# A change to a kernel

A Trainium2 kernel in Tile. Each change is traced through the code before it is run; then its result is given, and at the end why.

## The inputs

From the reference program:

~~~python
D_MODEL = 1024
BATCH = 1
SEQ = 256
DEPTH = 2
RWKV_HEADS = 8
RWKV_HEAD_DIM = 64
RWKV_WIDTH = RWKV_HEADS * RWKV_HEAD_DIM
DECAY_LORA = 64
ICLR_LORA = 64
GATE_LORA = 128
RWKV_GN_EPS = 64e-5
RWKV_COLS = 3 * RWKV_WIDTH + DECAY_LORA + ICLR_LORA + GATE_LORA
RWKV_SPLITS = (RWKV_WIDTH, 2 * RWKV_WIDTH, 3 * RWKV_WIDTH, 3 * RWKV_WIDTH + DECAY_LORA, 3 * RWKV_WIDTH + DECAY_LORA + ICLR_LORA)
NSA_Q_HEADS = 8
NSA_KV_HEADS = 2
NSA_GROUP = NSA_Q_HEADS // NSA_KV_HEADS
NSA_HEAD_DIM = 64
NSA_WIDTH = NSA_Q_HEADS * NSA_HEAD_DIM
CMP_STRIDE = 16
CMP_BLOCK = 2 * CMP_STRIDE
CMP_HIDDEN = 256
SEL_BLOCK = 64
SEL_TOPK = 16
WINDOW = 512
Q_BLOCK = 128
FORCE_SCORE = 1e4
NEG_INF = -1e30
ROPE_THETA = 500000.0
ROPE_DIM = NSA_HEAD_DIM // 4
KV_COLS = 6 * NSA_KV_HEADS * NSA_HEAD_DIM
NSA_GATE_COLS = 3 * NSA_Q_HEADS
MERGE_COLS = 2 * D_MODEL
IN_COLS = RWKV_COLS + NSA_WIDTH + KV_COLS + NSA_GATE_COLS + MERGE_COLS
N_EXPERTS = 16
N_GROUPS = 4
TOP_K = 2
D_EXPERT = 512
~~~

The reference program's inputs, by name, type and shape:

~~~text
x: float32 [1, 256, 1024]
c: float32 [1, 1024]
w_ada: float32 [2, 1024, 6144]
b_ada: float32 [2, 6144]
norm_g: float32 [2, 2, 1024]
w_in: float32 [2, 1024, 5144]
b_in: float32 [2, 5144]
rwkv_mu: float32 [2, 1792]
rwkv_w0: float32 [2, 512]
rwkv_w2: float32 [2, 64, 512]
rwkv_a0: float32 [2, 512]
rwkv_a2: float32 [2, 64, 512]
rwkv_g2: float32 [2, 128, 512]
rwkv_k_k: float32 [2, 512]
rwkv_k_a: float32 [2, 512]
rwkv_r_k: float32 [2, 8, 64]
rwkv_gn_g: float32 [2, 512]
rwkv_gn_b: float32 [2, 512]
qk_norm_g: float32 [2, 4, 64]
cmp_pos: float32 [2, 2, 32, 64]
cmp_w1: float32 [2, 2, 2048, 256]
cmp_w2: float32 [2, 2, 256, 64]
w_up_rwkv: float32 [2, 512, 1024]
w_up_nsa: float32 [2, 512, 1024]
w_out: float32 [2, 1024, 1024]
router_w: float32 [1024, 16]
router_b: float32 [16]
exp_w_gate: float32 [2, 16, 1024, 512]
exp_w_up: float32 [2, 16, 1024, 512]
exp_w_down: float32 [2, 16, 512, 1024]
~~~

## The kernel

This version passes the check below. Parts that the changes do not touch are left out, as marked.

~~~python
import itertools
import math
from contextlib import ExitStack, contextmanager
import numpy as np
import concourse.bass as bass
import concourse.tile as tile
from concourse import mybir
from concourse._compat import with_exitstack
F32 = mybir.dt.float32
F32R = mybir.dt.float32r
I32 = mybir.dt.int32
AF = mybir.ActivationFunctionType
ALU = mybir.AluOpType
AX = mybir.AxisListType
T = 256
D = 1024
L = 2
NK = D // 128
NE = 16
FIRST = (4, 5, 12, 13)
CAPS = (32,) * 5 + (64,) * 6 + (96,)
UNITS = (((0, 32), (1, 32), (2, 32), (3, 32)), ((11, 96), (4, 32)), ((5, 64), (6, 64)), ((7, 64), (8, 64)), ((9, 64), (10, 64)))
LATER = 0
PW = (1, 2, 4, 12)
STEPS = "x0 p0 x1 p1 a i0 a i1 k c0 a b x2 p2 h0 i2 a c1 x3 h1 p3 i3 a q0 z c2 c3 q1 m4 r"
K = dict(mlo=0, olo=0, at='a', pt='a', ss='v', ch=0, kp='v', bon='p', al='v', ysq='p', ya='p', yc='v', tha='p', ar='p', m='v', rsq='a', rope='p', ps=(2, 2, 2, 1, 1), mab=(0, 0, 0))
MS, MP, MQ = K["mab"]
XB = 4
SQV = 0
DUM = 0
RA_N, RB_N, RC_N, RE_N = 3, 5, 8, 2
NEG = -1e30
TINY = float(np.finfo(np.float32).tiny)
DEC = 0.5 * math.exp(-0.5)
GELU_C = math.sqrt(2.0 / math.pi)
MAGIC = float(0x5F3759DF)
V_ADA, V_NG, V_BIN, V_MU, V_W0, V_A0, V_KK, V_KA, V_RK, V_GNG, V_GNB, V_BM, V_C = (
    0, 48, 64, 78, 92, 96, 100, 104, 108, 112, 116, 120, 136)
NV = 144
C_ID, C_TRI, C_IO, C_LOW, C_KEY = 0, 128, 256, 512, 528
NC = 544
C_B64, C_SM, C_AM, C_CM, C_B8, C_LM, C_BM, C_DJ, C_RM, C_COS, C_SIN, C_CC, C_CS, C_RI, C_ST = (
    0, 128, 384, 640, 768, 896, 1088, 1096, 1104, 1360, 1376, 1392, 1400, 1408, 1410)
NR_ = 1442
R_B, R_G = 0, 1304
NR = 1304 + 256
M_WA, M_G2, M_C2, M_CP, M_WG = 0, 512, 1024, 1280, 1312
NM = 1312 + 192
def _rope(pos):
    inv = np.power(np.float32(500000.0), -np.arange(8, dtype=np.float32) * np.float32(2.0) / np.float32(16))
    ang = pos.astype(np.float32)[:, None] * inv[None, :].astype(np.float32)
    return np.cos(ang).astype(np.float32), np.sin(ang).astype(np.float32)
def _constants():
# ... lines 54 to 85 left out
    c[:32, C_CC:C_CC + 8] = np.tile(co, (2, 1))
    c[:32, C_CS:C_CS + 8] = np.tile(si, (2, 1))
# ... lines 88 to 92 left out
def tile_trunk(ctx: ExitStack, tc: tile.TileContext, a: dict, layers=L, dump=None):
    nc = tc.nc
    ve, ac, po, pe, sp = nc.vector, nc.scalar, nc.gpsimd, nc.tensor, nc.sync
    dump = dump or (lambda *x: None)
    cst = ctx.enter_context(tc.tile_pool(name="cst", bufs=1))
    ringa = ctx.enter_context(tc.tile_pool(name="ringa", bufs=RA_N, reuse_waits="tile"))
    lay = ctx.enter_context(tc.tile_pool(name="lay", bufs=1))
    tn = ctx.enter_context(tc.tile_pool(name="tn", bufs=2))
    phase = {}
    def psum_phase(name, **bufs):
        if phase:
            phase["stack"].close()
        phase["stack"] = ExitStack()
        phase["pool"] = phase["stack"].enter_context(
            tc.tile_pool(name="ps" + name, bufs=2, space=bass.MemoryType.PSUM, reuse_waits="tile"))
        phase["bufs"] = bufs
    def ps(tag):
        return phase["pool"].tile([128, 512], F32, name="ps_" + tag, tag=tag, bufs=phase["bufs"][tag])
    C = cst.tile([128, NC], F32, name="C")
    ac.dma_start(C[:, 0:128], a["cst"][:, 0:128])
    ident = C[:, C_ID:C_ID + 128]
    ones = cst.tile([128, 128], F32, name="ones")
    ve.memset(ones, 1.0)
    part32 = cst.tile([128, 1], F32, name="part32")
    ve.memset(part32, 1.0 / 32)
    mhalf = cst.tile([128, 1], F32, name="mhalf")
    ve.memset(mhalf, -0.5)
    xT = cst.tile([128, NK, T], F32, name="xT")
    rw = cst.tile([128, NK * NE + NE], F32, name="rw")
    @contextmanager
    def later(n):
        tc.cur_priority += n
        yield
        tc.cur_priority -= n
    def load(name, *idx, pool=None):
        w = (pool or ringa).tile([128, 2048], F32, name="w", tag="w")
        src = a[name]
        for i in idx:
            src = src[i]
        sp.dma_start(w, src)
        return w
    def rsqrt_n(x, n, pool, parts=128):
        it = pool.tile([128, n], I32, name="rs_i", tag=f"rs_i{n}", bufs=2)[:parts]
        h = pool.tile([128, n], F32, name="rs_h", tag=f"rs_h{n}", bufs=2)[:parts]
        t = pool.tile([128, n], F32, name="rs_t", tag=f"rs_t{n}", bufs=2)[:parts]
        ve.tensor_scalar(it, x.bitcast(I32), 1, None, op0=ALU.logical_shift_right)
# ... lines 139 to 141 left out
        for i in range(3):
            ve.tensor_mul(t, y, y)
            ve.tensor_mul(t, t, h)
            y2 = pool.tile([128, n], F32, name="rs_y", tag=f"rs_y{n}_{i % 2}", bufs=2)[:parts]
# ... lines 146 to 148 left out
    def rsqrt(x, n, pool, parts=128):
        if n not in PW:
            return rsqrt_n(x, n, pool, parts)
        y = pool.tile([128, n], F32, name="rs", tag=f"rs{n}")[:parts]
        persist["pow"] = po.tensor_tensor(y, x, mhalf[:parts].to_broadcast([parts, n]), op=ALU.pow)
        return y
    ENG = {"p": po, "v": ve, "a": ac}
    def cp(e, out, x):
        if e == "a":
            ac.activation(out, x, AF.Copy)
        else:
            ENG[e].tensor_copy(out, x)
    def sqr(e, out, x):
        if e == "a":
            ac.activation(out, x, AF.Square)
        else:
            ENG[e].tensor_mul(out, x, x)
    def bc(ap, shape):
        return ap.to_broadcast(shape)
    def load_vec(l, e=ac):
        v = lay.tile([128, NV], F32, name="vec", tag="vec", bufs=2)
        e.dma_start(v, a["vec"][l])
        return v
    def ada_begin(v):
        cs = lay.tile([128, NK], F32, name="cs", tag="cs")
        ac.activation(cs, v[:, V_C:V_C + 8], AF.Tanh, scale=0.5)
        ve.tensor_scalar(cs, cs, 0.5, 0.5, op0=ALU.mult, op1=ALU.add)
        ve.tensor_mul(cs, cs, v[:, V_C:V_C + 8])
        return cs
    def ada_piece(l, ci, mod, v, crow, pool):
        for j in range(4):
            w = pool.tile([128, D], F32, name="wa", tag="wa")
            sp.dma_start(w, a["ada"][l, ci, j // 2, :, (j % 2) * D:(j % 2) * D + D])
            o = 4 * ci + j
            ve.tensor_tensor_reduce(w, w, crow, 1.0, 0.0, op0=ALU.mult, op1=ALU.add, accum_out=mod[:, o:o + 1])
        ve.tensor_add(mod[:, ci * 4:ci * 4 + 4], mod[:, ci * 4:ci * 4 + 4], v[:, V_ADA + ci * 4:V_ADA + ci * 4 + 4])
    def sumsq(p, d, sq):
        ac.activation(sq, xT[:, d, :], AF.Square)
        j = 32 * (d % 4)
        pe.matmul(p[j:j + 32, 0:T], lhsT=ones[:, 0:32], rhs=sq, start=(d < 4), stop=(d >= 4), skip_group_check=True)
    def sumsq_end(p, r):
        ac.activation(r, p[:, 0:T], AF.Copy)
        p = ps("tr")
        for tt in range(2):
            pe.matmul(p[:, tt:tt + 1], lhsT=r[:, tt * 128:tt * 128 + 128], rhs=part32, start=True, stop=True)
        return p
    def norm_rs(p):
        ms = tn.tile([128, 2], F32, name="ms", tag="ms")
        ve.tensor_scalar(ms, p[:, 0:2], 1.0 / D, 1e-6, op0=ALU.mult, op1=ALU.add)
        return rsqrt(ms, 2, tn)
    def norm_gain(v, which, mod, sc0):
        G = tn.tile([128, NK], F32, name="ng", tag="ng")
        for i in (0, 4):
            o = V_NG + 8 * which + i
            ve.scalar_tensor_tensor(G[:, i:i + 4], mod[:, sc0 + i:sc0 + i + 4], 1.0, v[:, o:o + 4], op0=ALU.add, op1=ALU.mult)
        return G
    def rs_rows(rs):
        pr = ps("tr")
        for tt in range(2):
            pe.matmul(pr[:, tt * 128:tt * 128 + 128], lhsT=rs[:, tt:tt + 1].to_broadcast([128, 128]), rhs=ident,
                      start=True, stop=True)
        return pr
    def norm_apply(h2, pr, G, mod, sh0, room):
        for k in range(NK):
            t = room[k // 4][:, k % 4]
            sh = mod[:, sh0 + k:sh0 + k + 1]
            ve.scalar_tensor_tensor(t, xT[:, k, :], G[:, k:k + 1], pr[:, 0:T], op0=ALU.mult, op1=ALU.mult)
            ac.activation(h2[0][:, k, :], t, AF.Identity, bias=sh)
            ve.scalar_tensor_tensor(h2[1][:, k, :], t, sh, h2[0][:, k, :].bitcast(F32), op0=ALU.add, op1=ALU.subtract)
    def split(hi, lo, x, e=ve):
        ac.activation(hi, x, AF.Copy)
        e.tensor_sub(lo, x, hi.bitcast(F32))
    def split_w(pool, w, e=ve):
        wh, wl = [pool.tile([128, NK, 128], F32R, name=f"w2{i}", tag=f"w2{i}") for i in range(2)]
        split(wh, wl, w, e)
        return wh, wl
    def mm3(out, w2, x2, ks=range(NK)):
        for j in range(2):
            for k in ks:
                for i in range(2 - j):
                    pe.matmul(out, lhsT=w2[i][:, k, :], rhs=x2[j][:, k, :], start=(k == ks[0] and not (i or j)),
                              stop=(k == ks[-1] and j == 1), skip_group_check=True)
    persist = {}
    psum_phase("A0", **dict(zip(("mm", "tr", "rw", "sq", "rc"), K["ps"])))
    v = load_vec(0, sp)
    sp.dma_start(xT, a["x"])
    cs = ada_begin(v)
    mod = lay.tile([128, 48], F32, name="mod", tag="mod", bufs=2)
    with tc.tile_pool(name="start", bufs=8, reuse_waits="tile") as start:
        csx = start.tile([128, NK, 32], F32, name="csx", tag="csx", bufs=1)
        ve.tensor_copy(csx, bc(cs.unsqueeze(2), [128, NK, 32]))
        x2 = start.tile([128, NK, T], F32, name="x2", tag="x2", bufs=1)
        ac.activation(x2, xT, AF.Square)
        sq = start.tile([128, T], F32, name="sq", tag="sq", bufs=1)
# ... lines 243 to 247 left out
        for ci in (2, 0, 3, 1):
            p = ps("mm")
            for r in range(2):
                w = load("ada0", ci, r, pool=start)
                for j in range(4):
                    pe.matmul(p[32 * j:32 * j + 32, :], lhsT=csx[:, 4 * r + j], rhs=w[:, 512 * j:512 * j + 512],
                              start=(r == 0), stop=(r == 1), skip_group_check=True)
            rows_ = start.tile([128, 512], F32, name="adar", tag="adar", bufs=2)
            ac.activation(rows_, p, AF.Copy)
            p = ps("rw")
            for j in range(4):
                pe.matmul(p[:, j:j + 1], lhsT=rows_[:, 128 * j:128 * j + 128], rhs=part32, start=True, stop=True)
            ve.tensor_add(mod[:, ci * 4:ci * 4 + 4], p[:, 0:4], v[:, V_ADA + ci * 4:V_ADA + ci * 4 + 4])
    persist["mod"], persist["vec"] = mod, v
    ve.tensor_copy(C[0:1, 128:129], mod[0:1, 0:1])
    sp.dma_start(C[:, 128:], a["cst"][:, 128:NC])
    for l in range(layers):
        mod, v = persist["mod"], persist["vec"]
        persist["pow0"] = persist["pow"]
        todo = [(l, ci, mod, v) for ci in range(4, 12)]
        if l + 1 < layers:
            mod2, v2 = lay.tile([128, 48], F32, name="mod", tag="mod", bufs=2), load_vec(l + 1)
            persist["mod"], persist["vec"] = mod2, v2
            todo += [(l + 1, ci, mod2, v2) for ci in range(4)]
        def pair(name, pool):
            return [pool.tile([128, NK, T], F32R, name=f"{name}{i}", tag=f"{name}{i}") for i in range(2)]
        h2 = pair("h2", lay)
        P = ExitStack()
        adp = P.enter_context(tc.tile_pool(name=f"adp{l}", bufs=2, reuse_waits="tile"))
        wk = P.enter_context(tc.tile_pool(name=f"wk{l}", bufs=1, reuse_waits="tile"))
        wsp = P.enter_context(tc.tile_pool(name=f"wsp{l}", bufs=2, reuse_waits="tile"))
        def parts(k, n):
            return [wsp.tile([128, 1024], F32R, name=f"w2{i}", tag=f"w2{i}")[:, 0:k * n].rearrange("p (k n) -> p k n", k=k)
                    for i in range(2)]
        R = lay.tile([128, NR_], F32, name="R", tag="R")
        if l == 0:
            ve.tensor_copy(R[0:1, 0:1], mod[0:1, 4:5])
            sp.dma_start(R, a["cst"][:, NC:])
        row = wk.tile([128, NR], F32, name="row")
        mis = wk.tile([128, NM], F32, name="mis")
# ... lines 288 to 292 left out
        hv = wk.tile([128, 8], F32, name="hv")
        ve.tensor_scalar(hv, v[:, V_W0:V_W0 + 8], 0.5, None, op0=ALU.mult)
        hka = wk.tile([128, 8], F32, name="hka")
        ve.tensor_scalar(hka[:, 0:4], v[:, V_KA:V_KA + 4], 0.5, None, op0=ALU.mult)
        ve.tensor_scalar(hka[:, 4:8], v[:, V_KA:V_KA + 4], -0.5, 1.0, op0=ALU.mult, op1=ALU.add)
        omu = wk.tile([128, 28], F32, name="omu")
        ve.tensor_scalar(omu[:, 0:14], v[:, V_MU:V_MU + 14], -1.0, 1.0, op0=ALU.mult, op1=ALU.add)
        ve.tensor_mul(omu[:, 14:28], omu[:, 0:14], v[:, V_BIN:V_BIN + 14])
        hbm = wk.tile([128, 16], F32, name="hbm")
        ve.tensor_scalar(hbm, v[:, V_BM:V_BM + 16], 0.5, None, op0=ALU.mult)
        yaT = wk.tile([128, 4, T], F32, name="yaT")
        win = persist.pop("win", {})
        def wcol(ci, l=l, win=win):
            if ci not in win:
                win[ci] = load("win", l, ci).rearrange("p (k n) -> p k n", k=4 if 8 <= ci < 12 else NK)
            return win[ci]
        NA = ExitStack()
        nka = NA.enter_context(tc.tile_pool(name=f"nka{l}", bufs=1, reuse_waits="tile", side="right"))
        RP = ExitStack()
        rk3 = RP.enter_context(tc.tile_pool(name=f"ri{l}", bufs=1, reuse_waits="tile", side="right"))
        rk2 = RP.enter_context(tc.tile_pool(name=f"rk{l}", bufs=1, reuse_waits="tile", side="right"))
        RQ = ExitStack()
        rk1 = RQ.enter_context(tc.tile_pool(name=f"rp{l}", bufs=1, reuse_waits="tile"))
        def rt(shape, name, bufs=1, dt=F32):
            return (rk3 if name in ("Xs", "TT", "Tm", "Al") else rk2).tile([128] + shape, dt, name=name, tag=name, bufs=bufs)
        def rp(shape, name, bufs=1, dt=F32):
            return rk1.tile([128] + shape, dt, name=name, tag=name, bufs=bufs)
        norm_apply(h2, persist["pr"], norm_gain(v, 0, mod, 8), mod, 0, [rt([4, 256], "SC", 2) for _ in range(2)])
        def proj(col, j, out):
            ci, o = col
            w = wcol(ci)
            p = ps("mm")
            w2 = parts(NK, 128)
# ... lines 326 to 338 left out
        crow = lay.tile([128, D], F32, name="crow", tag="crow")
# ... lines 340 to 346 left out
        TL = rp([T], "TL")
# ... lines 348 to 352 left out
        ac.activation(sgl, x13, AF.Tanh, scale=0.5)
        ve.tensor_scalar(sgl, sgl, 0.5, 0.5, op0=ALU.mult, op1=ALU.add)
# ... lines 355 to 366 left out
        def channels(p):
            cols = [((2 + 3 * p + i) // 2, 128 * ((2 + 3 * p + i) % 2)) for i in range(3)]
            xr, xk, xv = rp([T], "xr", XB), rp([T], "xk", XB), rp([T], "xv", XB)
            proj(cols[0], p, xr)
            proj(cols[1], 4 + p, xk)
            proj(cols[2], 8 + p, xv)
            xs[p] = xr, xk, xv
        def prep(p):
# ... lines 375 to 389 left out
            GP = rt([4, 65], "GP", 2)
# ... lines 391 to 420 left out
            BK = rp([4, 128], "BK", 1)
# ... lines 422 to 424 left out
            AR, AT, RB = ARs[p % 2], ATs[p % 2], RBs[p % 2]
# ... lines 426 to 441 left out
            SC = rt([4, 256], "SC", 2)
# ... lines 443 to 455 left out
            UV = rt([4, 128], "UV", 2)
# ... lines 457 to 466 left out
        def inverse(p, AR, AT, RB, SC, UV, bkt, GP, gT, bon):
            heads = [slice(64 * h, 64 * h + 64) for h in range(2)]
            def products(p, x, y):
                for c in range(4):
                    for s in heads:
                        pe.matmul(p[s, c * 64:c * 64 + 64], lhsT=x[s, c, :], rhs=y(s, c), start=True, stop=True,
                                  skip_group_check=True)
                return p[:, 0:256].rearrange("p (c n) -> p c n", c=4)
            def turned(x):
                p = products(ps("rw"), x, lambda s, c: ident[s, s])
                y = rt([4, 64], "Tm", 2)
                ac.activation(y, p, AF.Copy)
                return y
# ... lines 480 to 489 left out
            AB = rt([8, 4, 8], "AB", 1)
            ac.activation(AB.rearrange("p s c t -> p (s c t)"), pab[:, 0:256], AF.Copy)
            X = rt([4, 8], "X", 2)
# ... lines 493 to 497 left out
            TT = rt([4, 64], "TT", 2)
# ... lines 499 to 501 left out
            for li in range(3):
# ... lines 503 to 510 left out
                TT = TTn
# ... lines 512 to 514 left out
        def chain(p, TTd, AR, AT, RB, SC, UV, bkt, GP, gT, bon):
            S = None
            pRY, pUS = ps("sq"), ps("rc")
            pR, pY = pRY[:, 0:256], pRY[:, 256:512]
            for c in range(4):
# ... lines 520 to 561 left out
                if c < 3:
                    S = Sn
# ... lines 564 to 587 left out
        def ada_step():
            if todo:
                ada_piece(*todo.pop(0), crow, adp)
        merged = iter(range(16))
        def merges(n):
            for j in itertools.islice(merged, n):
                w = wcol(12 + j // 2)
                p = ps("mm")
                w2 = parts(NK, 128)
                split(*w2, w[:, :, 128 * (j % 2):128 * (j % 2) + 128])
                mm3(p[:, 0:T], w2, h2)
                ac.activation(mth[:, j, :], p[:, 0:T], AF.Tanh, scale=0.5, bias=hbm[:, j:j + 1])
        def nt(shape, name, bufs=1, dt=F32, pool=None):
            return (pool or nka).tile([128] + shape, dt, name=name, tag=name, bufs=bufs)
        QK = nt([2, 12, 64], "QK")
        KC = nt([2, 256], "KC")
        VS = nt([2, 2, 128], "VS")
        GT = nt([2, 24], "GT")
        def tok(p, w2, k0, kn, n):
            for tt in range(2):
                for k in range(k0, k0 + kn):
                    for i, j in ((0, 0), (1, 0), (0, 1)):
                        pe.matmul(p[tt][:, 0:n], lhsT=h2[j][:, k, tt * 128:tt * 128 + 128], rhs=w2[i][:, k - k0, :],
                                  start=(k == 0 and not (i or j)), stop=(k == NK - 1 and j == 1), skip_group_check=True)
        def rows2(o, n):
            return row[:, o:o + n].unsqueeze(1).to_broadcast([128, 2, n])
# ... lines 614 to 616 left out
        KCZ = nt([2, 32], "KCZ")
        VC = nt([4, 64], "VC")
# ... lines 619 to 638 left out
        def compressed():
            p = [ps("mm") for _ in range(2)]
            for k0, kn in ((0, 3), (3, 3), (6, 2)):
                w2 = parts(kn, 280)
                split(w2[0][:, :, 0:256], w2[1][:, :, 0:256], wcol(7)[:, k0:k0 + kn])
                split(w2[0][:, :, 256:280], w2[1][:, :, 256:280], wgt[:, k0:k0 + kn])
                tok(p, w2, k0, kn, 280)
            for tt in range(2):
                ve.tensor_add(KC[:, tt], p[tt][:, 0:256], row[:, R_B:R_B + 256])
                ve.tensor_add(GT[:, tt], p[tt][:, 256:280], row[:, R_B + 1280:R_B + 1304])
            ac.activation(GT, GT, AF.Tanh, scale=0.5)
            ve.tensor_scalar(GT, GT, 0.5, 0.5, op0=ALU.mult, op1=ALU.add)
# ... lines 651 to 740 left out
        for step in STEPS.split():
# ... lines 742 to 746 left out
            elif step[0] == "p":
# ... lines 748 to 752 left out
                if n == 3:
                    RQ.close()
                    mg = P.enter_context(tc.tile_pool(name=f"mg{l}", bufs=1, reuse_waits="tile"))
                    mth = mg.tile([128, 16, T], F32, name="mth")
                    ybT = mg.tile([128, 4, T], F32, name="ybT")
# ... lines 758 to 777 left out
        NP = ExitStack()
        nkb = NP.enter_context(tc.tile_pool(name=f"nkb{l}", bufs=1, reuse_waits="tile", side="right"))
        def nt(shape, name, bufs=1, dt=F32):
            return nkb.tile([128] + shape, dt, name=name, tag=name, bufs=bufs)
        KZ = nt([2, 2, T], "KZ")
# ... lines 783 to 818 left out
        for g in range(2):
            E = []
            for qt in range(2):
                n = 128 * (qt + 1)
                S_ = nt([4, 2, n], f"S{qt}", 2)
# ... lines 824 to 844 left out
                for r in range(4):
                    for b in range(2):
                        if K["ss"] == "a" or (K["ss"] == "x" and b):
                            ac.activation(S_[:, r, b, 0:n], S_[:, r, b, 0:n], AF.Copy, scale=sm_[:, r, b:b + 1])
                        else:
                            ve.tensor_scalar(S_[:, r, b, 0:n], S_[:, r, b, 0:n], sm_[:, r, b:b + 1], None, op0=ALU.mult)
                E.append(S_)
            for hp in range(2):
                merges(2)
                ada_step()
                pts = []
                for i in range(2):
                    r = 2 * hp + i
                    PT = PTs[:, 768 * i:768 * i + 768].rearrange("p (b n) -> p b n", b=2)
                    for b in range(2):
                        p = ps("rw" if b else "tr")
                        pe.transpose(p[:, 0:128], E[0][:, r, b, 0:128], ident)
                        pe.transpose(p[:, 128:256], E[1][:, r, b, 0:128], ident)
                        pe.transpose(p[:, 256:384], E[1][:, r, b, 128:256], ident)
                        cp("a" if b else K["pt"], PT[:, b, :], p[:, 0:384])
                    pts.append(PT)
                po_ = ps("rc")
                for b in range(2):
# ... lines 868 to 877 left out
        dump(f"yb{l}", ybT)
        while todo:
            merges(2)
            ada_step()
# ... lines 882 to 884 left out
        E_ = ExitStack()
        ringb = E_.enter_context(tc.tile_pool(name=f"ringb{l}", bufs=RB_N, reuse_waits="tile", side="right"))
        bg = E_.enter_context(tc.tile_pool(name=f"bg{l}", bufs=1, reuse_waits="tile", side="right"))
        U = ExitStack()
        wsu = U.enter_context(tc.tile_pool(name=f"wsu{l}", bufs=2, reuse_waits="tile", side="right"))
        mx_ = P.enter_context(tc.tile_pool(name=f"mx{l}", bufs=1, reuse_waits="tile"))
        y2, m2 = pair("y2", mx_), pair("h2", lay)
        gmh = tn.tile([128, NK], F32, name="gmh", tag="gmh")
        ve.tensor_scalar(gmh, mod[:, 16:24], 0.5, None, op0=ALU.mult)
        wu = [load("up", l, i, pool=ringb).rearrange("p (k n) -> p k n", k=4) for i in range(4)]
        wo = [load("wout", l, q, pool=ringb).rearrange("p (k n) -> p k n", k=NK) for q in range(4)]
        units = [[(FIRST[0], 64), (FIRST[1], 64)], [(FIRST[2], 64), (FIRST[3], 64)]]
        units += [[(("s", q), n) for q, n in u] for u in UNITS]
        chunks = [(e, m, r) for u in units for m in range(3) for r in range(2) for e, n in u]
        loaded, places_, done = {}, {}, [0]
        slots = []
        def expert(e):
            if isinstance(e, int):
                return e
            if e not in places_:
                q = e[1]
                places_[e] = nc.values_load(order[0:1, q:q + 1], engines=(mybir.EngineType.SP,), min_val=0, max_val=NE - 1)
            return places_[e]
        def fetch(n=0):
            done[0] += n
            while len(loaded) < min(done[0] + len(slots), len(chunks)):
                i = len(loaded)
                e, m, r = chunks[i]
                w = slots[i % len(slots)].tile([128, 2048], F32, name="w", tag="w")
                sp.dma_start(w, a["exp"][l, expert(e), m, r])
                loaded[chunks[i]] = w
        for k in range(4):
            split(y2[0][:, k, :], y2[1][:, k, :], yaT[:, k, :])
            split(y2[0][:, 4 + k, :], y2[1][:, 4 + k, :], ybT[:, k, :])
        for j in range(NK):
            p = ps("mm")
            w2 = [wsu.tile([128, NK, 128], F32R, name=f"w2{i}", tag=f"w2{i}") for i in range(2)]
            for i in range(2):
                ks = slice(4 * i, 4 * i + 4)
                split(w2[0][:, ks], w2[1][:, ks], wu[2 * (j // 4) + i][:, :, (j % 4) * 128:(j % 4) * 128 + 128])
                mm3(p[:, i * 256:i * 256 + 256], w2, y2, range(4 * i, 4 * i + 4))
            ms_ = wsp.tile([128, 1024], F32, name="ms_", tag="w20")
# ... lines 927 to 932 left out
        ringc = E_.enter_context(tc.tile_pool(name=f"ringc{l}", bufs=RC_N, reuse_waits="tile"))
        slots += [ringa] * RA_N + [ringc] * RC_N + [ringb] * RB_N
        fetch()
        G2 = lay.tile([128, NK], F32, name="G2", tag="G2")
        ve.scalar_tensor_tensor(G2, mod[:, 32:40], 1.0, v[:, V_NG + 8:V_NG + 16], op0=ALU.add, op1=ALU.mult)
        hb = lay.tile([128, 1280], F32, name="hb", tag="R")
# ... lines 939 to 941 left out
        ht = bg.tile([128, 2, D], F32, name="ht", tag="ht")
# ... lines 943 to 946 left out
        lg = tn.tile([128, 128], F32, name="lg", tag="nt1")
# ... lines 948 to 950 left out
        lb = lay.tile([128, 16], F32, name="lb", tag="lb")
        ac.activation(lb, pl[:, 0:16], AF.Copy)
        ss = tn.tile([128, 2, 4], F32, name="ss", tag="ss")
        for d in range(NK):
            w = wo[d // 2]
            p = ps("mm")
            mm3(p[:, 0:T], split_w(wsu, w[:, :, (d % 2) * 128:(d % 2) * 128 + 128], po if K["olo"] and d % K["olo"] == 2 else ve), m2)
            ve.scalar_tensor_tensor(xT[:, d, :], p[:, 0:T], gmh[:, d:d + 1], xT[:, d, :], op0=ALU.mult, op1=ALU.add)
            if d % 2:
# ... lines 960 to 964 left out
                junk = [tn.tile([128, T], F32, name="nt1", tag="nt1") for _ in range(2)]
                ac.activation(junk[0], p[:, 0:256], AF.Square, accum_out=ss[:, 0, d // 2:d // 2 + 1])
                if SQV:
                    ve.tensor_copy(junk[1], p[:, 256:512])
                    ve.tensor_tensor_reduce(junk[1], junk[1], p[:, 256:512], 1.0, 0.0, op0=ALU.mult, op1=ALU.add,
                                        accum_out=ss[:, 1, d // 2:d // 2 + 1])
                else:
                    ac.activation(junk[1], p[:, 256:512], AF.Square, accum_out=ss[:, 1, d // 2:d // 2 + 1])
                ac.activation(ht[:, :, d * 128 - 128:d * 128 + 128], p.rearrange("p (a n) -> p a n", a=2), AF.Copy)
# ... lines 974 to 978 left out
        mo = E_.enter_context(tc.tile_pool(name=f"mo{l}", bufs=1, reuse_waits="tile"))
        def mt(shape, name, bufs=1, dt=F32):
            return mo.tile([128] + shape, dt, name=name, tag=name, bufs=bufs)
        gfh = mt([NK], "gfh")
        ve.tensor_scalar(gfh, mod[:, 40:48], 0.5, None, op0=ALU.mult)
        ms = tn.tile([128, 2], F32, name="ms", tag="ms")
        ve.tensor_reduce(ms, ss, axis=AX.X, op=ALU.add)
# ... lines 986 to 995 left out
        ve.tensor_scalar(sco, sco, 0.5, 0.5, op0=ALU.mult, op1=ALU.add)
# ... lines 997 to 1007 left out
        def ranks(x, m, name):
            xi, xj = x.unsqueeze(3).to_broadcast([128, m, 4, 4]), x.unsqueeze(2).to_broadcast([128, m, 4, 4])
            o = 32 * (m - 2)
            gt, eq = [scr[:, o + i * 16 * m:o + (i + 1) * 16 * m].rearrange("p (m i j) -> p m i j", m=m, i=4) for i in range(2)]
            ve.tensor_tensor(gt, xj, xi, op=ALU.is_gt)
            ve.tensor_tensor(eq, xj, xi, op=ALU.is_equal)
            low = C[:, C_LOW:C_LOW + 16].rearrange("p (i j) -> p i j", i=4).unsqueeze(1).to_broadcast([128, m, 4, 4])
            ve.tensor_mul(eq, eq, low)
            ve.tensor_add(gt, gt, eq)
            r = hs[:, 384 + 8 * (m - 2):384 + 8 * (m - 2) + 4 * m].rearrange("p (m i) -> p m i", i=4)
            ve.tensor_reduce(r, gt, axis=AX.X, op=ALU.add)
            return r
        gr = ranks(gs, 2, "g")
        ve.tensor_scalar(gr, gr, 0.0, None, op0=ALU.is_equal)
# ... lines 1022 to 1024 left out
        ve.tensor_scalar(s8, er, 1.5, None, op0=ALU.is_lt)
        chosen = ve.tensor_mul(s8, s8, gr.rearrange("p a g -> p (a g)").unsqueeze(2).to_broadcast([128, 8, 4]))
        def low_part(q):
            for tt in range(2):
                ve.scalar_tensor_tensor(htl[:, tt, 256 * q:256 * q + 256], ht[:, tt, 256 * q:256 * q + 256], rs[:, tt:tt + 1],
                                        hth[:, tt, 256 * q:256 * q + 256].bitcast(F32), op0=ALU.mult, op1=ALU.subtract)
# ... lines 1031 to 1051 left out
        sws = [mt([1], f"sw{i}") for i in range(3)]
        ys = lay.tile([128, 2, 512], F32R, name="ys", tag="crow")
        xeA = mt([NK, T], "xeA")
        xeB = bg.tile([128, 2, D], F32, name="xeB", tag="ht").rearrange("p a n -> p (a n)").rearrange("p (k t) -> p k t", k=NK)
        xes = [xeA, xeB]
        iota = C[:, C_IO:C_IO + 256]
        def gather(OH, xe, n=T):
            for kq in range(4):
                p = ps("rw")
                for k in range(2):
                    kk_ = 2 * kq + k
                    for i, h in enumerate((hth, htl)):
                        for tt in range(2):
                            pe.matmul(p[:, k * 256:k * 256 + n], lhsT=h[:, tt, kk_ * 128:kk_ * 128 + 128], rhs=OH[:, tt, 0:n],
                                      start=(i == 0 and tt == 0), stop=(i == 1 and tt == 1), skip_group_check=True)
                for k in range(2):
                    kk_ = 2 * kq + k
                    ac.activation(xe[:, kk_, 0:n], p[:, k * 256:k * 256 + n], AF.Identity, scale=G2[:, kk_:kk_ + 1],
                                  bias=mod[:, 24 + kk_:25 + kk_])
        def first(x, i):
            return x.rearrange("p t (a e) -> p t a e", a=2)[:, :, i, 4:6]
        def blocks_of(i):
            if i < 2:
                return [(first(rkp, i), first(wt, i), 2, 64)]
            u = UNITS[i - 2]
            if len({n for _, n in u}) == 1:
                q, n = u[0]
                return [(srt[:, 0:2, q:q + len(u)], srt[:, 2:4, q:q + len(u)], len(u), n)]
            return [(srt[:, 0:2, q:q + 1], srt[:, 2:4, q:q + 1], 1, n) for q, n in u]
        OHs = {}
        def pick(us, xe, then=None):
            OH = mt([2, 256], "OH", 1, F32R)
            o = 0
            for i in us:
                OHs[i] = OH[:, :, o:o + 128]
                for rk, _, m, n in blocks_of(i):
                    out = OH[:, :, o:o + m * n].rearrange("p t (e s) -> p t e s", e=m)
                    made = ve.tensor_tensor(out, iota[:, 0:n].unsqueeze(1).unsqueeze(1).to_broadcast([128, 2, m, n]),
                                            rk.unsqueeze(3).to_broadcast([128, 2, m, n]), op=ALU.is_equal)
                    o += m * n
            if then:
                with tc.issue_after(made.ins):
                    then()
            gather(OH, xe, o)
        def spread(OW, sw, put):
            pw = ps("tr")
            for tt in range(2):
                pe.transpose(pw[:, tt * 128:tt * 128 + 128], OW[:, tt], ident)
            if sw is not None:
                ve.tensor_reduce(sw, pw[:, 0:T], axis=AX.X, op=ALU.add)
            for out, sl in put:
                ve.tensor_scalar(out, pw[sl, 0:T], 0.0, None, op0=ALU.is_gt)
        def prepare(i):
            OW = mt([2, 128], "OW")
            o = 0
            for _, w, m, n in blocks_of(i):
                ve.tensor_mul(OW[:, :, o:o + m * n].rearrange("p t (e s) -> p t e s", e=m),
                              OHs[i][:, :, o:o + m * n].bitcast(F32).rearrange("p t (e s) -> p t e s", e=m),
                              w.unsqueeze(3).to_broadcast([128, 2, m, n]))
                o += m * n
            spread(OW, sws[i % 2], ((ohTs[i % 2], slice(0, 128)),))
        def gated(p_g, p_u, sw, h):
            for i in range(2):
                o = slice(256 * i, 256 * i + 256)
                ac.activation(h[:, o], p_g[:, o], AF.Tanh, scale=0.5)
                ve.scalar_tensor_tensor(h[:, o], h[:, o], 1.0, p_g[:, o], op0=ALU.add, op1=ALU.mult)
                ve.scalar_tensor_tensor(h[:, o], p_u[:, o], sw, h[:, o], op0=ALU.mult, op1=ALU.mult)
        def turn(h, parts, hsT):
            for i in range(2):
                p = ps("tr")
                for f in range(2):
                    pe.transpose(p[:, f * parts:f * parts + parts], h[:, 256 * i + f * 128:256 * i + f * 128 + 128],
                                 ident[0:parts, 0:parts])
                ac.activation(hsT[:, 2 * i:2 * i + 2].rearrange("p f s -> p (f s)"), p[:, 0:2 * parts], AF.Copy)
        def scatter(p, cols, pss=None, store=False):
            split(ys[:, 0], ys[:, 1], p)
            for j in range(0, len(cols), 2):
                p = ps("rw")
                for i, (d, o, ohT) in enumerate(cols[j:j + 2]):
                    for n in range(2):
                        pe.matmul(p[:, i * 256:i * 256 + 256], lhsT=ys[:, n, o:o + 128], rhs=ohT, start=(n == 0), stop=(n == 1),
                                  skip_group_check=True)
                for i, (d, o, ohT) in enumerate(cols[j:j + 2]):
                    ve.scalar_tensor_tensor(xT[:, d, :], p[:, i * 256:i * 256 + 256], gfh[:, d:d + 1], xT[:, d, :],
                                            op0=ALU.mult, op1=ALU.add)
                    if store:
                        sp.dma_start(a["out"][:, d, :], xT[:, d, :])
                    if pss is not None:
                        sumsq(pss, d, xes[0][:, d, :])
        def lanes(i):
            o = 0
            for e, n in units[i]:
                for w in (64,) if n == 64 else (32,) * (n // 32):
                    yield e, o, w
                    o += w
        def hidden(i):
            xe = xes[(i // 2) % 2]
            pg, pu = ps("mm"), ps("mm")
            for m, p in ((0, pg), (1, pu)):
                for r in range(2):
                    for k in range(4 * r, 4 * r + 4):
                        for e, o, n in lanes(i):
                            w = loaded[e, m, r].rearrange("p (k n) -> p k n", k=4)
                            x = 128 * (i % 2) + o
                            pe.matmul(p[o:o + n, :], lhsT=xe[:, k, x:x + n], rhs=w[:, k % 4, :],
                                      start=(k == 0), stop=(k == NK - 1), skip_group_check=True)
                    fetch(len(units[i]))
            gated(pg, pu, sws[i % 2], hs)
        def down(i, hsT):
            p2 = [ps("mm"), ps("mm")]
            for r in range(2):
                for g, n in itertools.product(range(2), repeat=2):
                    for e, o, m in lanes(i):
                        w = loaded[e, 2, r].rearrange("p (k n) -> p k n", k=2)
                        pe.matmul(p2[n][o:o + m, :], lhsT=hsT[:, 2 * r + g, o:o + m],
                                  rhs=w[:, g, n * 512:n * 512 + 512], start=(r + g == 0), stop=(r + g == 2), skip_group_check=True)
                fetch(len(units[i]))
            return p2
        lo, hi = slice(0, 64), slice(64, 128)
        def rest(xe):
            with tc.If(nc.values_load(over[0:1, 16:17], min_val=0, max_val=T) > 0, preferred_fallthrough_block=False):
                rk2 = mt([2, 16], "rk2")
                ve.tensor_sub(rk2, rkp, cap.unsqueeze(1).to_broadcast([128, 2, 16]))
                OW = scr[:, 0:256].rearrange("p (a s) -> p a s", a=2)
                for e in range(NE):
                    n = nc.values_load(over[0:1, e:e + 1], min_val=0, max_val=T)
                    with tc.If(n > 0):
                        wl = {(m, r): load("exp", l, e, m, r, pool=ringb if m or r else ringe) for m in range(3) for r in range(2)}
                        OH = mt([2, 256], "OH", 1, F32R)
                        for tt in range(2):
                            ve.tensor_scalar(OH[:, tt], iota, rk2[:, tt, e:e + 1], None, op0=ALU.is_equal)
                        gather(OH, xe)
                        def block(b):
                            for tt in range(2):
                                for i in range(2):
                                    ve.tensor_scalar(OW[:, tt, 64 * i:64 * i + 64], iota[:, 64 * b:64 * b + 64], rk2[:, tt, e:e + 1],
                                                     wt[:, tt, e:e + 1], op0=ALU.is_equal, op1=ALU.mult)
                            ohTx = mt([2, T], "OH", 1, F32R)
                            po.memset(ohTx.bitcast(F32), 0.0)
                            spread(OW, sws[2], ((ohTx[lo, 0], lo), (ohTx[hi, 1], hi)))
                            p = ps("mm")
                            for k in range(NK):
                                for m in range(2):
                                    w = wl[m, k // 4].rearrange("p (k n) -> p k n", k=4)
                                    pe.matmul(p[64 * m:64 * m + 64, :], lhsT=xe[:, k, 64 * b:64 * b + 64], rhs=w[:, k % 4, :],
                                              start=(k == 0), stop=(k == NK - 1), skip_group_check=True)
                            gated(p[0:64], p[64:128], sws[2][0:64], scr[0:64])
                            turn(scr[0:64], 64, hsTs[1])
                            p = ps("mm")
                            for f in range(4):
                                w = wl[2, f // 2].rearrange("p (k n) -> p k n", k=2)
                                for m in range(2):
                                    pe.matmul(p[64 * m:64 * m + 64, :], lhsT=hsTs[1][:, f, :], rhs=w[:, f % 2, 512 * m:512 * m + 512],
                                              start=(f == 0), stop=(f == 3), skip_group_check=True)
                            scatter(p, [(d, 128 * (d % 4), ohTx[:, d // 4]) for d in range(NK)])
                        block(0)
                        for b in range(1, 4):
                            with tc.If(n > 64 * b):
                                block(b)
# ... lines 1211 to 1239 left out
        ringe = E_.enter_context(tc.tile_pool(name=f"ringe{l}", bufs=RE_N, reuse_waits="tile"))
        slots += [ringe] * RE_N
        fetch()
        pick((0, 1), xes[0], lambda: [low_part(q) for q in range(1, 4)])
        prepare(0)
        sort()
        for i in range(len(units)):
            last = i == len(units) - 1
            hidden(i)
            if last:
                if l + 1 < layers:
                    persist["win"] = {ci: load("win", l + 1, ci).rearrange("p (k n) -> p k n", k=NK) for ci in range(RA_N - 1)}
                rest(xes[1 - (i // 2) % 2])
            turn(hs, 128, hsTs[0])
            p2 = down(i, hsTs[0])
            if last and l + 1 < layers:
                persist["win"][RA_N - 1] = load("win", l + 1, RA_N - 1).rearrange("p (k n) -> p k n", k=NK)
            if not last:
                if i % 2:
                    pick([j for j in (i + 1, i + 2) if j < len(units)], xes[((i + 1) // 2) % 2])
                prepare(i + 1)
            pss = ps("mm") if last and l + 1 < layers else None
            for n in range(2):
                scatter(p2[n], [(d, 128 * (d % 4), ohTs[i % 2]) for d in range(4 * n, 4 * n + 4)], pss,
                        last and l + 1 == layers)
            if pss is not None:
                persist["rs"] = norm_rs(sumsq_end(pss, xes[0][:, 0, :]))
        E_.close()
        if l + 1 < layers:
            psum_phase(f"A{l + 1}", **dict(zip(("mm", "tr", "rw", "sq", "rc"), K["ps"])))
            persist["pr"] = rs_rows(persist["rs"])
        dump(f"xo{l}", xT)
    phase["stack"].close()
def _layout(inp):
# ... lines 1274 to 1276 left out
    def col(v, n):
        return v.reshape(n, 128).T
    vec, rows, mis, win, cmpw, up, out = [], [], [], [], [], [], []
    for l in range(L):
        b = f["b_in"][l]
        bm = b[3096:].reshape(2, 8, 128).transpose(1, 0, 2).reshape(16, 128)
        vec.append(np.concatenate([
            col(f["b_ada"][l], 48), col(f["norm_g"][l].reshape(-1), 16), col(b[:1792], 14), col(f["rwkv_mu"][l], 14),
            col(f["rwkv_w0"][l], 4), col(f["rwkv_a0"][l], 4), col(f["rwkv_k_k"][l], 4), col(f["rwkv_k_a"][l], 4),
            col(f["rwkv_r_k"][l].reshape(-1), 4), col(f["rwkv_gn_g"][l], 4), col(f["rwkv_gn_b"][l], 4), bm.T,
            col(f["c"][0], 8)], axis=1))
        rows.append(np.concatenate([b[2304:3072], b[1792:2304], b[3072:3096], f["qk_norm_g"][l].reshape(-1)]))
        w = f["w_in"][l]
        r_, k_, v_ = w[:, 0:512], w[:, 512:1024], w[:, 1024:1536]
# ... lines 1291 to 1296 left out
        wide = wl[:, 2048:3072].reshape(2, 4, 128, 2, 512).transpose(3, 0, 2, 1, 4).reshape(4, 128, 2048)
        win.append(np.concatenate([narrow[:8], wide, narrow[12:]]))
        mis.append(np.concatenate([
            np.concatenate([f["rwkv_w2"][l], f["rwkv_a2"][l]], axis=0), f["rwkv_g2"][l],
            f["cmp_w2"][l].reshape(2, 2, 128, 64).transpose(2, 0, 1, 3).reshape(128, 256),
            f["cmp_pos"][l].reshape(2, 16, 128).transpose(2, 0, 1).reshape(128, 32),
            w[:, 3072:3096].reshape(NK, 128, 24).transpose(1, 0, 2).reshape(128, 192)], axis=1))
        cmpw.append(f["cmp_w1"][l].reshape(2, 2, 8, 128, 256).transpose(0, 1, 3, 2, 4).reshape(2, 2, 128, 2048))
        up.append(np.stack([f[n][l].reshape(4, 128, 2, 512)[:, :, h].transpose(1, 0, 2).reshape(128, 2048)
                            for h in range(2) for n in ("w_up_rwkv", "w_up_nsa")]))
        out.append(f["w_out"][l].reshape(NK, 128, 4, 256).transpose(2, 1, 0, 3).reshape(4, 128, 2048))
    r["vec"], r["row"], r["mis"], r["win"] = (np.stack(z) for z in (vec, rows, mis, win))
    r["cmp"], r["up"], r["out"] = (np.stack(z) for z in (cmpw, up, out))
    r["ada0"] = f["w_ada"][0, :, 0:2048].reshape(2, 4, 128, 4, 512).transpose(3, 0, 2, 1, 4).reshape(4, 2, 128, 2048)
    r["ada"] = f["w_ada"].reshape(L, D, 12, 2, 2, 128).transpose(0, 2, 3, 5, 4, 1).reshape(L, 12, 2, 128, 2048)
    r["c"] = f["c"]
    r["router"] = np.concatenate([f["router_w"].reshape(NK, 128, NE).transpose(1, 0, 2).reshape(128, NK * NE),
                                  np.broadcast_to(f["router_b"], (128, NE))], axis=1)
    r["exp"] = np.stack([f["exp_w_gate"].reshape(L, NE, 2, 4, 128, 512).transpose(0, 1, 2, 4, 3, 5).reshape(L, NE, 2, 128, 2048),
                         f["exp_w_up"].reshape(L, NE, 2, 4, 128, 512).transpose(0, 1, 2, 4, 3, 5).reshape(L, NE, 2, 128, 2048),
                         f["exp_w_down"].reshape(L, NE, 2, 2, 128, D).transpose(0, 1, 2, 4, 3, 5).reshape(L, NE, 2, 128, 2048)],
# ... lines 1318 to 1320 left out
def kernel(**inputs):
# ... lines 1322 to 1325 left out
    a = {k[3:]: nc.dram_tensor(k, v.shape, mybir.dt.from_np(v.dtype), kind="ExternalInput").ap() for k, v in arrays.items()}
    w_out = a.pop("out")
    a["wout"] = w_out
    a["out"] = nc.dram_tensor("y", (128, NK, T), F32, kind="ExternalOutput").ap()
# ... lines 1330 to 1335 left out
~~~

## The check

Each version is built for the chip and then run in the instruction-level simulator with its race detector on. The run must end, and the outputs must be finite and agree with the reference within bounds. A version can fail by a data race, a semaphore race, a deadlock, NaN or inf, wrong values, a read of memory that it has not written, or a refusal by the build. The simulator fills memory that was never written with NaN and refuses most reads of bytes that still belong to an earlier tile. Tile gives a tile its slot at its first write; tiles of one tag take their slots in the order in which the code first writes them, while other ready work may be reordered; a deadlock over slots is found when the kernel is built.

## Change 1, to the kernel above

~~~diff
--- before.py
+++ after.py
@@ -29,6 +29,7 @@
 SQV = 0
 DUM = 0
 RA_N, RB_N, RC_N, RE_N = 3, 5, 8, 2
+LAG = 6
 NEG = -1e30
 TINY = float(np.finfo(np.float32).tiny)
 DEC = 0.5 * math.exp(-0.5)
@@ -268,7 +269,7 @@
         if l + 1 < layers:
             mod2, v2 = lay.tile([128, 48], F32, name="mod", tag="mod", bufs=2), load_vec(l + 1)
             persist["mod"], persist["vec"] = mod2, v2
-            todo += [(l + 1, ci, mod2, v2) for ci in range(4)]
+            nxt = mod2, v2
         def pair(name, pool):
             return [pool.tile([128, NK, T], F32R, name=f"{name}{i}", tag=f"{name}{i}") for i in range(2)]
         h2 = pair("h2", lay)
@@ -896,7 +897,9 @@
         units = [[(FIRST[0], 64), (FIRST[1], 64)], [(FIRST[2], 64), (FIRST[3], 64)]]
         units += [[(("s", q), n) for q, n in u] for u in UNITS]
         chunks = [(e, m, r) for u in units for m in range(3) for r in range(2) for e, n in u]
-        loaded, places_, done = {}, {}, [0]
+        if l + 1 < layers:
+            chunks += [("ada", ci, r) for ci in (2, 0, 3, 1) for r in range(2)]
+        loaded, places_, done, ahead = {}, {}, [0], []
         slots = []
         def expert(e):
             if isinstance(e, int):
@@ -911,8 +914,12 @@
                 i = len(loaded)
                 e, m, r = chunks[i]
                 w = slots[i % len(slots)].tile([128, 2048], F32, name="w", tag="w")
-                sp.dma_start(w, a["exp"][l, expert(e), m, r])
                 loaded[chunks[i]] = w
+                if e == "ada":
+                    sp.dma_start(w, a["ada"][l + 1, m, r])
+                    ahead.append((done[0], m, r, w))
+                else:
+                    sp.dma_start(w, a["exp"][l, expert(e), m, r])
         for k in range(4):
             split(y2[0][:, k, :], y2[1][:, k, :], yaT[:, k, :])
             split(y2[0][:, 4 + k, :], y2[1][:, 4 + k, :], ybT[:, k, :])
@@ -1055,6 +1062,24 @@
         xeB = bg.tile([128, 2, D], F32, name="xeB", tag="ht").rearrange("p a n -> p (a n)").rearrange("p (k t) -> p k t", k=NK)
         xes = [xeA, xeB]
         iota = C[:, C_IO:C_IO + 256]
+        def crow_again():
+            x, t = xeB[:, :, 128:256], xeB[:, :, 0:128]
+            ac.dma_start(x, a["c"].rearrange("a (k n) -> a k n", k=NK).to_broadcast([128, NK, 128]))
+            ac.activation(t, x, AF.Tanh, scale=0.5)
+            po.tensor_scalar(t, t, 0.5, 0.5, op0=ALU.mult, op1=ALU.add)
+            po.tensor_mul(x, x, t)
+            return x
+        def ada_ahead(n):
+            while ahead and ahead[0][0] + n <= done[0]:
+                _, ci, r, w = ahead.pop(0)
+                mod2, v2 = nxt
+                for i in range(2):
+                    o = 4 * ci + 2 * r + i
+                    x = w[:, i * D:i * D + D].rearrange("p (k n) -> p k n", k=NK)
+                    ve.tensor_tensor_reduce(x, x, crow2, 1.0, 0.0, op0=ALU.mult, op1=ALU.add, accum_out=mod2[:, o:o + 1])
+                if r:
+                    s = slice(ci * 4, ci * 4 + 4)
+                    ve.tensor_add(mod2[:, s], mod2[:, s], v2[:, V_ADA + ci * 4:V_ADA + ci * 4 + 4])
         def gather(OH, xe, n=T):
             for kq in range(4):
                 p = ps("rw")
@@ -1156,6 +1181,7 @@
                             pe.matmul(p[o:o + n, :], lhsT=xe[:, k, x:x + n], rhs=w[:, k % 4, :],
                                       start=(k == 0), stop=(k == NK - 1), skip_group_check=True)
                     fetch(len(units[i]))
+                    ada_ahead(LAG)
             gated(pg, pu, sws[i % 2], hs)
         def down(i, hsT):
             p2 = [ps("mm"), ps("mm")]
@@ -1166,6 +1192,7 @@
                         pe.matmul(p2[n][o:o + m, :], lhsT=hsT[:, 2 * r + g, o:o + m],
                                   rhs=w[:, g, n * 512:n * 512 + 512], start=(r + g == 0), stop=(r + g == 2), skip_group_check=True)
                 fetch(len(units[i]))
+                ada_ahead(LAG)
             return p2
         lo, hi = slice(0, 64), slice(64, 128)
         def rest(xe):
@@ -1254,10 +1281,13 @@
             p2 = down(i, hsTs[0])
             if last and l + 1 < layers:
                 persist["win"][RA_N - 1] = load("win", l + 1, RA_N - 1).rearrange("p (k n) -> p k n", k=NK)
+                ada_ahead(0)
             if not last:
                 if i % 2:
                     pick([j for j in (i + 1, i + 2) if j < len(units)], xes[((i + 1) // 2) % 2])
                 prepare(i + 1)
+                if i == 3 and l + 1 < layers:
+                    crow2 = crow_again()
             pss = ps("mm") if last and l + 1 < layers else None
             for n in range(2):
                 scatter(p2[n], [(d, 128 * (d % 4), ohTs[i % 2]) for d in range(4 * n, 4 * n + 4)], pss,
~~~

### Trace

1. The diff, hunk by hunk.
- `LAG = 6`: a constant.
- `todo` in layer 0 falls from 12 pieces to 8. `nxt = mod2, v2` keeps the pair.
- `chunks` gains eight `("ada", ci, r)` entries in layer 0, and `ahead` is a new list.
- `fetch` records `loaded` before the DMA. For ada entries it loads `a["ada"][l + 1, m, r]` into a ring tile of tag `w` and appends `(done[0], m, r, w)`.
- `crow_again` writes both halves of `xeB` through an ACT-queue DMA, ScalarE and GpSimd. `ada_ahead` reads ring tiles and `crow2` on VectorE and writes `mod2`.
- `hidden` and `down` call `ada_ahead(LAG)` after each fetch.
- The main loop calls `ada_ahead(0)` after the last `down`, and sets `crow2` at `i == 3`.
- No new pool or tag appears, so there is no space growth.

2. Do fewer `todo` items leave `merges` unfinished? `while todo: merges(2); ada_step()` couples the two, and `mth` needs all 16. Part of the step loop and lines 882 to 884 are left out. But layer 1 of the passing code already starts with `range(4, 12)` alone, which is eight items. Layer 0 now has that same count, and the printed merge calls do not depend on `l`. Eight items are enough there.

3. Chunk counts. Units have 2, 2, 4, 2, 2, 2, 2 experts, and six chunks per expert: 12+12+24+12+12+12+12 = 96. With ada that is 104. The first `fetch()` sees 3+8+5 = 16 slots and loads chunks 0 to 15. After `slots += [ringe] * RE_N` there are 18, and chunks 16 and 17 go to `ringe`. Chunk 18 goes to `slots[0]`, and so on modulo 18. Before unit i, `done` is 0, 12, 24, 48, 60, 72, 84.

4. Ada load times. The limit is `done + 18`.
- At done = 78 the limit is 96, so no ada chunk is loaded.
- At done = 80 (last fetch of `hidden(5)`): chunks 96 and 97, slots 6 and 7, `ringc`.
- At 82: 98 and 99, slots 8 and 9. At 84: 100 (slot 10, `ringc`) and 101 (slot 11, `ringb`).
- At 86 (first fetch of `hidden(6)`): 102 and 103, slots 12 and 13, `ringb`.

Is the old occupant read by then? Chunk 96 replaces 78, chunk 97 replaces 79. Unit 5 spans 72 to 83, and 78 and 79 are m=1, r=1, whose matmuls precede the fetch to 80. Chunks 102 and 103 replace 84 and 85, read in `hidden(6)` at m=0, r=0 just before that fetch. Every new tile asks for a slot whose readers are already in the code.

5. Consumption. `ahead[0][0] + 6 <= done[0]`: entries stamped 80 go at 86, those stamped 82 at 88, 84 at 90, 86 at 92. In `down(5)` done is 82 and 84, so nothing goes. `hidden(6)` steps through 86, 88, 90, 92, so all eight are consumed inside it. `ada_ahead(0)` finds an empty list.

6. Could `rest` deadlock over `ringb`? It loads five tiles per overflowing expert there, while 101, 102 and 103 occupy three of its five slots, with 86 and 87 in the other two. Were an ada reader placed after the `If` and made to wait for it, the slot could not be released. By step 5, the last ada read is at done = 92 in `hidden(6)`, and `rest(...)` is called after `hidden(i)`. Chunks 86 and 87 are read in `hidden(6)` as well. The one load to `ringe` replaces chunk 88 or 89, also read. No release lies behind the block.

7. The `win` prefetch in `ringa`: its last chunks are 90, 91, 92 (slots 0, 1, 2). Ada chunks use slots 6 to 13 only, so its rotation is as before. `win` 0 and 1 replace 90 and 91 after `hidden(6)`, and `win` 2 replaces 92 after `down(6)`. Nothing moves there.

8. Is `crow2` bound before use? It is assigned at the end of trip i = 3. The first nonempty consumption is in trip 6. Earlier calls stop at the empty `ahead` or at the stamp test, so the free name is never touched unbound. In layer 1 `ahead` is a fresh empty list and no ada chunk exists.

9. Does `xeB` stay intact? `xes[(i // 2) % 2]` gives `xeB` for units 2, 3 and 6, and `xeA` for 4 and 5. At i = 3 the pick of (4, 5) targets `xes[0]`. So `crow_again` comes after the last read of `xeB` by `hidden(3)`, and Tile orders the DMA and ScalarE writes behind those matmuls. The pick at i = 5 has list [6]. UNITS[4] has two experts of 64, so `o` = 128, and `gather` writes `xe[:, kk_, 0:128]`. That overwrites `t`, after the GpSimd multiply has read it, and leaves 128:256 alone. `hidden(6)` uses `x = 128 * 0 + o`, within the first half. `rest` gets `xes[1 - 1]`, which is `xeA`, and `sumsq` also uses `xes[0]`. The vector survives.

10. Values in `crow_again`. `r["c"] = f["c"]` is [1, 1024], viewed [1, 8, 128] and broadcast to 128 partitions. The destination has the same shape, row step 256, partitions in dim 0 as the Trainium skill's DMA page requires. A source may repeat. The dtype is F32 on both sides, so no cast is asked of the ACT queue. Then tanh(c/2), times 0.5 plus 0.5, times c, which is the formula of `ada_begin`. GpSimd touches SBUF only. Element (k, n) is feature 128k + n.

11. Weight indexing. `r["ada"]` is [L, 12, 2, 128, (2, D)]. `ada_piece` takes `j // 2` and half `j % 2` with o = 4ci + j. The new code takes r and i with `o = 4 * ci + 2 * r + i`, so j = 2r + i. `w[:, i * D:i * D + D]` viewed as (k n) pairs with `crow2` in the same feature order. Both `tensor_tensor_reduce` inputs are [128, 8, 128]. Does the accumulator sum over both free axes? The earlier uses have one free axis. The Trainium skill describes it as a per-partition accumulator for the instruction, which gives the full 1024-term sum. It does not spell out this shape, so a small doubt remains. Both inputs start at partition 0, so the quadrant hang does not arise.

12. `mod2`. Its first write moves to trip 6. Tag `mod` has two buffers, with one held by `mod`, so a slot is free. Order is (2,0), (2,1), (0,0), (0,1), (3,0), (3,1), (1,0), (1,1); each `if r` add follows all four of its columns. Columns 0 to 15 are complete before layer 1 reads `mod[:, 8:16]` in `norm_gain` and 0 to 7 in `norm_apply`. Columns 16 to 47 come from layer 1's own `todo`. `v2` was loaded at the top of layer 0.

13. Queue cycles. VectorE's ada work waits on SP loads. Those wait on matmul reads of chunks up to 85, which need the pick at i = 5, earlier on VectorE. `gated(6)` follows the ada work and none of these loads needs it. There is no cycle.

14. Weighing. No step ended in a fault. The riskiest access is the ada tiles 101 to 103 in `ringb` ahead of `rest`. It is closed by `while ahead and ahead[0][0] + n <= done[0]`, which reaches 86 + 6 = 92 inside `hidden(6)`. The next is `crow2` in the upper half of `xeB`, closed by the last pick's 128 columns. The remaining doubt is the three-dimensional reduce form. The forecast is that the version should pass.

Verdict before the run: it passes the check (chance of passing: 88 in 100).

### Result

The version passed the check.

## Why change 1 passed

A near version read memory that it had not written, or went out of bounds:

~~~text
RuntimeError: Attempt to read data for sbuf tensor mod_194 (id: 32) accessed memory that's uninitialized
~~~

From that version to this one:

~~~diff
--- before.py
+++ after.py
@@ -899,5 +899,5 @@
         chunks = [(e, m, r) for u in units for m in range(3) for r in range(2) for e, n in u]
         if l + 1 < layers:
-            pass
+            chunks += [("ada", ci, r) for ci in (2, 0, 3, 1) for r in range(2)]
         loaded, places_, done, ahead = {}, {}, [0], []
         slots = []
@@ -1064,7 +1064,6 @@
         iota = C[:, C_IO:C_IO + 256]
         def crow_again():
-            w = pair("h2", lay)[0].rearrange("p k t -> p (k t)").bitcast(F32)
-            x, t = w[:, 0:D], w[:, D:2 * D]
-            ac.dma_start(x, a["c"].to_broadcast([128, D]))
+            x, t = xeB[:, :, 128:256], xeB[:, :, 0:128]
+            ac.dma_start(x, a["c"].rearrange("a (k n) -> a k n", k=NK).to_broadcast([128, NK, 128]))
             ac.activation(t, x, AF.Tanh, scale=0.5)
             po.tensor_scalar(t, t, 0.5, 0.5, op0=ALU.mult, op1=ALU.add)
@@ -1077,5 +1076,5 @@
                 for i in range(2):
                     o = 4 * ci + 2 * r + i
-                    x = w[:, i * D:i * D + D]
+                    x = w[:, i * D:i * D + D].rearrange("p (k n) -> p k n", k=NK)
                     ve.tensor_tensor_reduce(x, x, crow2, 1.0, 0.0, op0=ALU.mult, op1=ALU.add, accum_out=mod2[:, o:o + 1])
                 if r:
@@ -1285,11 +1284,9 @@
                 ada_ahead(0)
             if not last:
-                if i in (1, 3):
-                    pick((i + 1, i + 2), xes[((i + 1) // 2) % 2])
+                if i % 2:
+                    pick([j for j in (i + 1, i + 2) if j < len(units)], xes[((i + 1) // 2) % 2])
                 prepare(i + 1)
-                if i == 4:
-                    pick((6,), xes[1])
-                    if l + 1 < layers:
-                        crow2 = crow_again()
+                if i == 3 and l + 1 < layers:
+                    crow2 = crow_again()
             pss = ps("mm") if last and l + 1 < layers else None
             for n in range(2):
~~~

The easiest break is in layer 1's modulation. The change removes `todo += [(l + 1, ci, mod2, v2) for ci in range(4)]`, the printed writer of `mod2` columns 0 to 15. Layer 1 reads those columns first, in `norm_gain(v, 0, mod, 8)` and in `norm_apply`. Its own `todo` begins at ci 4, so it supplies only columns 16 to 47.

The line that keeps this right is `chunks += [("ada", ci, r) for ci in (2, 0, 3, 1) for r in range(2)]`. It adds eight chunks, each giving two columns through `accum_out=mod2[:, o:o + 1]`, so all sixteen are written. They are loaded when `done[0]` is 80, 82, 84 and 86, and reduced at 86, 88, 90 and 92, all inside `hidden(6)`.

The near version has `pass` at that place. No ada chunk is fetched, `ahead` stays empty, and `ada_ahead` never reaches its write. Its message names `mod_194` as uninitialized. The reader is likely `norm_gain` or `norm_apply` of layer 1, since the message names only the tensor. The rule comes from the stated check: memory never written may as a rule not be read.

The early finish also matters. The ada tiles in `ringb` have their last readers before `rest`, which may ask that pool for five tiles. The vector in `xeB` survives because the pick for unit 6 fills only 128 columns.

The trace in hindsight. The forecast was right. Step 12 decided it, with the counts of steps 3 to 5: eight chunks, sixteen columns, all before layer 1. The final ranking put the `ringb` tiles first, while the near version's run points at the writer of `mod2`, which step 12 had closed.

The result settles step 11's doubt for the simulator: `tensor_tensor_reduce` over a [128, 8, 128] view builds and gives accepted values. The same form on a chip is not run. Step 10's F32 source and step 11's host layout rest in part on left-out lines of `_layout` and `kernel`. Step 2 leaned on layer 1's eight items, because part of the step loop is not printed.

To carry over. When work that fills a tile for the next layer moves from one list to another, count the columns the new list writes and confirm that all are written before the next layer's first read. Then check that borrowed ring tiles have their last reader before any conditional block that takes the same pool.
